# A change to a kernel

A Trainium2 kernel in raw Bass for eight cores. Each change is traced through the code before it is run; then its result is given, and at the end why.

## The inputs

From the reference program:

~~~python
D_MODEL = 1024
BATCH = 8
SEQ = 4096
DEPTH = 1
N_HEADS = 8
HEAD_DIM = 64
D_ATTN = N_HEADS * HEAD_DIM
BLOCK = 256
TOPK = 3
Q_CHUNK = 32
NUM_BUCKETS = 32
MAX_DISTANCE = 128
D_RNN = D_MODEL
RNN_BLOCKS = 16
RNN_BLOCK_DIM = D_RNN // RNN_BLOCKS
CONV_WIDTH = 4
LRU_C = 8.0
D_FF = 4 * D_MODEL
EPS = 1e-6
IN_SPLITS = (D_ATTN, D_ATTN, D_ATTN, D_RNN, D_RNN, D_MODEL, D_MODEL)
D_IN = sum(IN_SPLITS)
kernel_name = "hybrid_moba_rglru_gated_block"
def setup_inputs(seed: int = 0) -> dict:
    key = jax.random.key(seed)
    ks = jax.random.split(key, 20)
    L, D = DEPTH, D_MODEL
    nrm = lambda k, shape, s: jax.random.normal(k, shape, jnp.float32) * s
    u = jax.random.uniform(ks[13], (L, D_RNN), jnp.float32, minval=0.9, maxval=0.999)
    sa = u ** (1.0 / LRU_C)
    lam = jnp.log(sa) - jnp.log1p(-sa)
    return {
        "x": nrm(ks[0], (BATCH, SEQ, D), 1.0),
        "norm1_w": 1.0 + nrm(ks[1], (L, D), 0.02),
        "w_in": nrm(ks[2], (L, D, D_IN), D ** -0.5),
        "b_gate": nrm(ks[3], (L, 2, D), 0.1),
        "q_norm_w": 1.0 + nrm(ks[4], (L, HEAD_DIM), 0.02),
        "k_norm_w": 1.0 + nrm(ks[5], (L, HEAD_DIM), 0.02),
        "rel_bias": nrm(ks[6], (NUM_BUCKETS, N_HEADS), 0.2),
        "conv_w": nrm(ks[7], (L, CONV_WIDTH, D_RNN), CONV_WIDTH ** -0.5),
        "conv_b": nrm(ks[8], (L, D_RNN), 0.02),
        "w_rg_a": nrm(ks[9], (L, RNN_BLOCKS, RNN_BLOCK_DIM, RNN_BLOCK_DIM), RNN_BLOCK_DIM ** -0.5),
        "b_rg_a": nrm(ks[10], (L, D_RNN), 0.1),
        "w_rg_i": nrm(ks[11], (L, RNN_BLOCKS, RNN_BLOCK_DIM, RNN_BLOCK_DIM), RNN_BLOCK_DIM ** -0.5),
        "b_rg_i": nrm(ks[12], (L, D_RNN), 0.1),
        "lru_lambda": lam,
        "w_proj_attn": nrm(ks[14], (L, D_ATTN, D), D_ATTN ** -0.5),
        "w_proj_rnn": nrm(ks[15], (L, D_RNN, D), D_RNN ** -0.5),
        "w_out": nrm(ks[16], (L, D, D), D ** -0.5),
        "norm2_w": 1.0 + nrm(ks[17], (L, D), 0.02),
        "w_ff1": nrm(ks[18], (L, D, D_FF), D ** -0.5),
        "w_ff2": nrm(ks[19], (L, D_FF, D), D_FF ** -0.5),
    }
~~~

## The kernel

This version passes the check below. Parts that the changes do not touch are left out, as marked.

~~~python
import os
import math
import contextlib
import numpy as np
import ml_dtypes
import concourse.bass as bass
import concourse.mybir as mybir
from concourse.bass_utils import run_bass_kernel_spmd
F32 = mybir.dt.float32
BF16 = mybir.dt.bfloat16
AF = mybir.ActivationFunctionType
ALU = mybir.AluOpType
AX = mybir.AxisListType
S, D, NH, DH = 4096, 1024, 8, 64
DIN, DFF = 5632, 4096
NT, CH, NCH, TPC = 32, 512, 8, 4
NB = 16
EPS = 1e-6
NEG = -30000.0
NCORES = 8
class Prog:
    ENGS = ('sync', 'scalar', 'vector', 'gpsimd', 'tensor')
    LAT = 200.0
    def __init__(self):
        self.ops = []
        self.barriers = []
        self.nowaw = set()
        self.fam = []
        self.dbg = None
        self.alias = {}
        self.run = {}
        self.bind = {}
        self.pool = (5, 6, 7)
    def add(self, eng, fn, reads=(), writes=(), dsem=None, cost=100.0, nbytes=0, nowaw=False, fam=None):
        self.ops.append((eng, fn, tuple(reads), tuple(writes), dsem, float(cost), nbytes))
        self.fam.append(fam)
        if nowaw:
            self.nowaw.add(len(self.ops) - 1)
        return len(self.ops) - 1
    def barrier(self):
        self.barriers.append(len(self.ops))
# ... lines 42 to 79 left out
    def _schedule(self, deps, window):
# ... lines 81 to 89 left out
        LAT = self.LAT
# ... lines 91 to 216 left out
    def emit(self, nc, final_wait_keys=(), window=256):
# ... lines 218 to 239 left out
        def skip(j, i):
            return (ops[j][0] == 'tensor' and ops[i][0] == 'tensor'
                    and ops[j][4] is None and ops[i][4] is None)
# ... lines 243 to 272 left out
        for sname in sem_names:
            sems[sname] = stack.enter_context(nc.semaphore(sname.replace(':', '_')))
# ... lines 275 to 305 left out
                def _(e):
                    run_engine('sync', e)
                @block.scalar
                def _(e):
                    run_engine('scalar', e)
                @block.vector
                def _(e):
                    run_engine('vector', e)
                @block.gpsimd
                def _(e):
                    run_engine('gpsimd', e)
                @block.tensor
                def _(e):
                    run_engine('tensor', e)
class Late:
    def __init__(self, gid, fn):
        self.gid = gid
        self.fn = fn
        self.rep = fn(5)
        self.shape = self.rep.shape
        self.dtype = self.rep.dtype
    def __getitem__(self, k):
        return Late(self.gid, lambda b: self.fn(b)[k])
    def rearrange(self, pat, **kw):
        return Late(self.gid, lambda b: self.fn(b).rearrange(pat, **kw))
class Banks:
    def __init__(self, aps):
        self.aps = aps
    def __getitem__(self, i):
        return self.aps[i] if i < 1000 else Late(i, lambda b: self.aps[b])
class Arena:
    def __init__(self, t, nbytes):
        self.t = t
        self.cap = nbytes
        self.off = 0
    def mark(self):
        return self.off
    def reset(self, m):
        self.off = m
    def at(self, off, free_shape, dtype):
        keep, self.off = self.off, off
        v = self.alloc(free_shape, dtype)
        self.off = keep
        return v
    def alloc(self, free_shape, dtype):
        esz = 4 if dtype == F32 else 2
        nel = 1
        for s_ in free_shape:
            nel *= s_
        nbytes = nel * esz
        off = (self.off + 63) // 64 * 64
        assert off + nbytes <= self.cap, ("arena overflow", off, nbytes, self.cap)
        self.off = off + nbytes
        v = self.t[:, off // 2:(off + nbytes) // 2]
        if dtype == F32:
            v = v.bitcast(F32)
        if len(free_shape) == 2:
            v = v.rearrange("p (a b) -> p a b", a=free_shape[0], b=free_shape[1])
        elif len(free_shape) == 3:
            v = v.rearrange("p (a b c) -> p a b c", a=free_shape[0], b=free_shape[1], c=free_shape[2])
        return v
def _t5_bucket(n):
    n = np.maximum(n, 0)
    nf = np.maximum(n, 1).astype(np.float32)
    large = 16 + (np.log(nf / np.float32(16)) / np.float32(math.log(8.0)) * np.float32(16)).astype(np.int32)
    large = np.minimum(large, 31)
    return np.where(n < 16, n, large)
def _host_consts():
# ... lines 374 to 376 left out
    G = np.zeros((33, 384), np.float32)
# ... lines 378 to 386 left out
    E = np.zeros((NH, 16, S), np.float32)
# ... lines 388 to 401 left out
def build_nc(debug=False, phases=(1, 2, 3)):
    nc = bass.Bass("TRN2", target_bir_lowering=False)
    dt_in = lambda name, shape, dt=F32: nc.dram_tensor(name, list(shape), dt, kind="ExternalInput").ap()
# ... lines 405 to 415 left out
    wrga_d = dt_in("w_rg_a", [16, 64, 64])
    wrgi_d = dt_in("w_rg_i", [16, 64, 64])
    cid_d = dt_in("c_identb", [128, 128], BF16)
    cJ_d = dt_in("c_J", [128, 128], BF16)
    cG_d = dt_in("c_G", [33, 384])
    cE_d = dt_in("c_E", [NH, 16, S], BF16)
    cm_d = dt_in("c_mtab", [128, 512], BF16)
    out_d = nc.dram_tensor("out", [NCH, 8, 128, CH], F32, kind="ExternalOutput").ap()
    dram = lambda name, shape, dt=BF16: nc.dram_tensor(name, list(shape), dt, kind="Internal").ap()
    scr_w = dram("scr_w", [NH, 384])
    scr_k = dram("scr_k", [NH, 80, S])
# ... lines 427 to 437 left out
    P = Prog()
    ARENA_BYTES = 212480
    st = contextlib.ExitStack()
    with st:
        arena_t = st.enter_context(nc.sbuf_tensor("arena", [128, ARENA_BYTES // 2], BF16))
        AR = Arena(arena_t, ARENA_BYTES)
        psum_t = st.enter_context(nc.psum_tensor("bank", [128, 4096], F32))
        bankf = [psum_t[:, i * 512:(i + 1) * 512] for i in range(8)]
        bankb = Banks([b.bitcast(BF16) for b in bankf])
        bankf = Banks(bankf)
        def _fsize(ap):
            n_ = 1
            for d_ in ap.shape[1:]:
                n_ *= d_
            return n_
        def op(eng, meth, reads, writes, cost=None, **kw):
            if cost is None:
                if eng == 'tensor':
                    nmov = _fsize(kw['rhs']) if 'rhs' in kw else 128
                    cost = max(nmov, 128) / 2.4 + 6.0
                    if 'rhs' in kw and kw['rhs'].dtype == F32:
                        cost *= 5
                else:
                    ref_ap = kw.get('out', kw.get('ap', kw.get('in_')))
                    nel = _fsize(ref_ap)
                    if eng == 'scalar':
                        cost = nel * 0.8333 + (98.0 if ref_ap.dtype == BF16 else 170.0)
                        for o_ in ('scale', 'bias'):
                            if o_ in kw and not isinstance(kw[o_], float):
                                cost += 89.0
                    elif eng == 'vector':
                        f_ = 1.04
                        if meth in ('tensor_tensor', 'scalar_tensor_tensor', 'tensor_reduce'):
                            f_ = 1.08
                            if meth == 'tensor_reduce':
                                nel = _fsize(kw['in_'])
                        elif meth == 'tensor_tensor_scan':
                            f_ = 2.2
                        elif kw.get('in_', kw.get('in0', ref_ap)).dtype == BF16 and ref_ap.dtype == BF16:
                            f_ = 0.52
                        cost = nel * f_ + 145.0
                    else:
                        f_ = 2.3 if meth == 'tensor_tensor' else 1.0
                        cost = nel * f_ + 150.0
            fam = None
            if eng == 'scalar' and 'func' in kw:
                fam = {AF.Exp: 'exp', AF.Tanh: 'tanh', AF.Ln: 'ln', AF.Sqrt: 'sqrt'}.get(kw['func'])
            late = [k_ for k_ in kw if isinstance(kw[k_], Late)]
            def go(e):
                a_ = dict(kw)
                for k_ in late:
                    a_[k_] = kw[k_].fn(P.bind[kw[k_].gid])
                return getattr(e, meth)(**a_)
            return P.add(eng, go, reads, writes, cost=cost, fam=fam)
        def dma(q, out, in_, dsem, reads, writes, nowaw=False, run=2048, **kw):
            esz = 4 if in_.dtype == F32 else 2
            nb = esz * in_.shape[0] * _fsize(in_)
            i = P.add(q, lambda e, kw=kw: e.dma_start(out=out, in_=in_, **kw), reads, writes, dsem=dsem,
                      cost=(1200.0 if q == 'gpsimd' else 400.0), nbytes=nb, nowaw=nowaw)
            P.run[i] = run
            return i
        K = 1024
# ... lines 500 to 509 left out
        qkcol = AR.alloc([2], F32)
        qkw = AR.alloc([1], F32)
        ssqk = AR.alloc([2, 16], F32)
        kmsum = AR.alloc([4, 2], F32)
        kmT = AR.alloc([4, 32], BF16)
        gm = AR.alloc([NH, 16], F32)
        top8 = AR.alloc([NH, 8], F32)
        maskb = AR.alloc([NH, 16], BF16)
        wbda = AR.alloc([8, 128], BF16)
        wbdi = AR.alloc([8, 128], BF16)
        sq = AR.alloc([1024], F32)
        nsq = [sq[:, 0:512], sq[:, 512:1024]]
        nacc = [AR.alloc([CH], F32) for _ in range(2)]
        nrs = nacc[0]
        qk = [AR.alloc([512], BF16) for _ in range(2)]
        kst = AR.alloc([4, CH], BF16)
        qst = AR.alloc([4, CH], BF16)
        maskT = AR.alloc([CH], BF16)
        vst = AR.alloc([NH, TPC, 128], BF16)
        NPT = 4
        PT = [AR.alloc([1024], BF16) for _ in range(NPT)]
        NG = 6
        kg = [AR.alloc([1024], BF16) for _ in range(NG)]
        vg = [AR.alloc([1024], BF16) for _ in range(NG)]
        qb = [AR.alloc([CH], BF16) for _ in range(2)]
        oT = [AR.alloc([CH], BF16) for _ in range(2)]
        rden = AR.alloc([CH], F32)
        BT = AR.alloc([NH, 256], BF16)
        hT = AR.alloc([8, CH], BF16)
        r0 = (AR.off + 63) // 64 * 64
        AR.reset(r0)
        NR = 2
        xr, cv, cvb, rr, ii, aa, gq = [], [], [], [], [], [], []
        for _ in range(NR):
            xr.append(AR.alloc([CH + 3], F32))
            cv.append(AR.alloc([CH], F32))
            cvb.append(AR.alloc([CH], BF16))
            rr.append(AR.alloc([CH], F32))
# ... lines 548 to 551 left out
        oaT = AR.alloc([4, CH], BF16)
        t1 = AR.alloc([CH], F32)
        t2 = AR.alloc([CH], F32)
        mT = AR.alloc([8, CH], BF16)
        xres = nsq
        r1 = AR.off
        u0 = (AR.off + 63) // 64 * 64
        AR.reset(u0)
        uT = AR.alloc([32, CH], BF16)
        x1T = AR.at(u0, [8, CH], F32)
        xT = AR.at(u0 + 16 * K, [8, CH], F32)
        hX = AR.at(u0, [8, CH], BF16)
        NWS = 5
        ws = [AR.alloc([4096], BF16) for _ in range(NWS)]
        build_nc.sbuf = (AR.off, ARENA_BYTES)
        xk = lambda m: ['uT%d' % (16 + 2 * m), 'uT%d' % (17 + 2 * m)]
        x1k = lambda m: ['uT%d' % (2 * m), 'uT%d' % (2 * m + 1)]
        hTk = ['hT%d' % i for i in range(8)]
        mTk = ['mT%d' % i for i in range(8)]
        wfree = list(range(NWS))
        wused = {}
        def take(nm, img, n_):
            if nm in wused:
                return wused[nm]
            i = wfree.pop(0)
            wused[nm] = i
            dma('sync', ws[i][:, 0:n_], img, 'ld_ws%d' % i, ['im_' + nm], ['ws%d' % i])
            return i
        def done(nm):
            wfree.append(wused.pop(nm))
        AR.reset(r0)
        stg = [AR.alloc([4096], F32) for _ in range(3)]
        assert AR.off <= r1, (AR.off, r1)
        AR.reset(u0)
        tabx = AR.alloc([NH], F32)
        Gs = AR.alloc([384], F32)
        Js = AR.alloc([128], BF16)
        wrow = AR.alloc([384], BF16)
        hk = AR.alloc([8, 256], BF16)
        for i in range(16):
            P.alias['uT%d' % i] = ['tabx', 'Gs', 'Js', 'wrow', 'hk']
        stk = ['stg%d_%d' % (j, pc) for j in range(3) for pc in range(4)]
        for i in range(NR):
            for nm in ('xr', 'xrh', 'cv', 'cvb', 'rr', 'ii', 'aa', 'gq'):
                P.alias['%s%d' % (nm, i)] = stk
        for nm in ['ornT%d' % i for i in range(8)] + mTk + ['oaT', 't1', 't2']:
            P.alias[nm] = stk
        def xslot(c):
            return (x1T, x1k, 'y') if c == 1 else (xT, xk, 'x')
        def hslot(c):
            return {1: (mT, 'mT'), 2: (hX, 'uT')}.get(c, (hT, 'hT'))
        def load_xT(c, parts=1):
            xt, xkk, nm = xslot(c)
            for pc in range(parts):
                w_ = 8 // parts
                keys = [k_ for m in range(pc * w_, (pc + 1) * w_) for k_ in xkk(m)]
                dma('sync', xt[:, pc * w_:(pc + 1) * w_, :], xT_d[c][:, pc * w_:(pc + 1) * w_, :], nm + 'T%d' % pc, [], keys)
        def load_stage(j):
            for pc in range(4):
                dma('sync', stg[j][:, pc * 1024:(pc + 1) * 1024], wqkv_d[j][:, pc * 1024:(pc + 1) * 1024], 'stg%d_%d' % (j, pc), [], ['stg%d_%d' % (j, pc)])
        def conv_stage(j):
            i = wfree.pop(0)
            wused['qkv%d' % j] = i
            for pc in range(4):
                ce = ('scalar', 'vector')[pc % 2]
                op(ce, 'copy' if ce == 'scalar' else 'tensor_copy', ['stg%d_%d' % (j, pc)], ['ws%d' % i], out=ws[i][:, pc * 1024:(pc + 1) * 1024],
                   in_=stg[j][:, pc * 1024:(pc + 1) * 1024])
        def keep_stage(j):
            i = wused['qkv%d' % j]
            dma('sync', img_qkv[j], ws[i], 'iq%d' % j, ['ws%d' % i], ['im_qkv%d' % j])
        op('vector', 'memset', [], ['tabx'], ap=tabx[32:33, :], constant=NEG)
        op('vector', 'memset', [], ['onesf'], ap=onesf, constant=1.0)
        load_xT(0, 4)
        dma('gpsimd', nwc, nw_d, 'c0b', [], ['nwc'])
        dma('gpsimd', tabx[0:32, :], relb_d, 'c1a', ['tabx'], ['tabx'])
        dma('gpsimd', Gs[0:33, :], cG_d, 'c1b', [], ['Gs'])
        dma('gpsimd', Js, cJ_d, 'c1c', [], ['Js'])
        dma('sync', identb, cid_d, 'c0a', [], ['identb'])
        for j in range(3):
            load_stage(j)
        dma('gpsimd', qkcol, qk_d, 'c0e', [], ['qkcol'])
        dma('gpsimd', mtab, cm_d.rearrange("p (a b c) -> p a b c", a=2, b=16, c=16), 'c0d', [], ['mtab'])
        dma('gpsimd', scr_k[:, 64:80, :], cE_d, 'c4', [], ['kE'])
        dma('gpsimd', pvec, pvec_d.rearrange("p (t j) -> p t j", t=8, j=11), 'c0c', [], ['pvec'])
        op('tensor', 'matmul', ['tabx', 'Gs'], ['B7'], out=bankf[7][0:8, 0:384], lhsT=tabx[0:33, :], rhs=Gs[0:33, :], start=True, stop=True)
        op('vector', 'tensor_copy', ['B7'], ['wrow'], out=wrow[0:8, :], in_=bankf[7][0:8, 0:384])
        dma('gpsimd', scr_w, wrow[0:8, :], 'c2', ['wrow'], ['scr_w'])
        dma('gpsimd', hk, bass.AP(scr_w.tensor, 0, [[1, 128], [384, 8], [1, 256]]), 'c3', ['scr_w'], ['hk'])
        op('gpsimd', 'memset', [], ['vst'], ap=vst.rearrange("p a b c -> p (a b c)"), constant=1.0)
        op('vector', 'memset', [], ['kmT'], ap=kmT.rearrange("p a b -> p (a b)"), constant=0.0)
        op('vector', 'memset', [], ['halo'], ap=halo.rearrange("p a b -> p (a b)"), constant=0.0)
        op('vector', 'memset', [], ['hstate'], ap=hstate, constant=0.0)
        op('gpsimd', 'memset', [], ['wbda'], ap=wbda.rearrange("p a b -> p (a b)"), constant=0.0)
        op('gpsimd', 'memset', [], ['wbdi'], ap=wbdi.rearrange("p a b -> p (a b)"), constant=0.0)
        casts = []
        for src, img, nm, n_ in ((wrnn_d, img_rnn, 'rnn', 4), (wgat_d, img_gat, 'gat', 8), (wout_d, img_o, 'o', 2), (w1_d, img_1, 'w1_', 8), (w2_d, img_2, 'w2_', 8)):
            for i in range(n_):
                casts.append((nm + str(i), src[i][:, :, 0:512], img[i].rearrange("p (a b) -> p a b", b=512)))
        def cast_next(mark=None):
            if casts:
                nm, src, img = casts.pop(0)
                dma('gpsimd', img, src, 'im_' + nm, [mark] if mark else [], ['im_' + nm])
        gctr = [0]
        dctr = [999]
        gset = [(0, 1, 2, 3, 4, 5, 6)]
        pvset = [(4, 5)]
        def gb():
            gctr[0] += 1
            if gset[0] is None:
                dctr[0] += 1
                return dctr[0]
            return gset[0][gctr[0] % len(gset[0])]
        def norm_square(m, src, skeys):
            d_, dk = (nacc[m], 'nacc%d' % m) if m < 2 else (nsq[m % 2], 'nsq%d' % (m % 2))
            op('scalar', 'activation', skeys, [dk], out=d_, in_=src, func=AF.Square)
            if m >= 2:
                op('gpsimd' if m % 2 else 'vector', 'tensor_tensor', ['nacc%d' % (m % 2), dk], ['nacc%d' % (m % 2)], out=nacc[m % 2], in0=nacc[m % 2], in1=d_, op=ALU.add)
        def norm_stat():
            bk = gb()
            op('vector', 'tensor_tensor', ['nacc0', 'nacc1'], ['nacc0'], out=nacc[0], in0=nacc[0], in1=nacc[1], op=ALU.add)
            op('tensor', 'matmul', ['nacc0', 'onesf'], ['B%d' % bk], out=bankf[bk], lhsT=onesf, rhs=nacc[0], start=True, stop=True)
            op('scalar', 'activation', ['B%d' % bk], ['nacc0'], out=nrs, in_=bankf[bk], func=AF.Ln, scale=1.0 / D, bias=EPS)
            op('scalar', 'activation', ['nacc0'], ['nacc0'], out=nrs, in_=nrs, func=AF.Exp, scale=-0.5)
        def norm_apply(m, src, skeys, wcol, dst, dkey):
            op('vector', 'scalar_tensor_tensor', skeys + ['nacc0', 'nwc'], [dkey], out=dst, in0=src, scalar=nwc[:, wcol:wcol + 1], in1=nrs, op0=ALU.mult, op1=ALU.mult)
        def FE_norm(c, first=False):
            L = []
            if not first:
                L.append((0.1, lambda: load_xT(c)))
            for m in range(8):
                L.append((0.1, lambda m=m: norm_square(m, xslot(c)[0][:, m, :], xslot(c)[1](m))))
            L.append((2.5, norm_stat))
            return L
        def FE_apply(c):
            xt, xkk, _ = xslot(c)
            ht, hk_ = hslot(c)
            for m in range(8):
                norm_apply(m, xt[:, m, :], xkk(m), m, ht[:, m, :], hk_ + '%d' % m)
            if c:
                dma('sync', scr_h[c], ht.rearrange("p a b -> p (a b)"), 'sh' + hk_, [hk_ + '%d' % m for m in range(8)], ['scr_h%d' % c])
        fctr = [0]
        def fproj(c, tl, nm):
            ht, hk_ = hslot(c)
            bk = gb()
            w_ = wused[nm]
            for dt_ in range(8):
                op('tensor', 'matmul', [hk_ + '%d' % dt_, 'ws%d' % w_], ['B%d' % bk], out=bankf[bk], lhsT=ht[:, dt_, tl * 128:(tl + 1) * 128],
                   rhs=ws[w_][:, dt_ * 512:(dt_ + 1) * 512], start=(dt_ == 0), stop=(dt_ == 7))
            return bk
        def fnormT(bk):
            i = fctr[0] % 2
            fctr[0] += 1
            sk, qk_k, ss = 'nsq%d' % i, 'qk%d' % i, 'ss%d' % i
            op('scalar', 'activation', ['B%d' % bk], [sk], out=nsq[i], in_=bankf[bk], func=AF.Square)
            op('vector', 'tensor_reduce', [sk], [ss], out=ssqk[:, i, 0:8], in_=nsq[i].rearrange("p (a b) -> p a b", a=8, b=64), axis=AX.X, op=ALU.add)
            op('scalar', 'activation', [ss], [ss], out=ssqk[:, i, 8:16], in_=ssqk[:, i, 0:8], func=AF.Ln, scale=1.0 / DH, bias=EPS)
            op('scalar', 'activation', [ss], [ss], out=ssqk[:, i, 0:8], in_=ssqk[:, i, 8:16], func=AF.Exp, scale=-0.5)
            op('vector', 'tensor_tensor', ['B%d' % bk, ss], [qk_k], out=qk[i].rearrange("p (a b) -> p a b", a=8, b=64),
               in0=bankf[bk].rearrange("p (a b) -> p a b", a=8, b=64), in1=ssqk[:, i, 0:8].unsqueeze(2).to_broadcast([128, 8, 64]), op=ALU.mult)
            bt = gb()
            for pr in range(4):
                op('tensor', 'transpose', [qk_k, 'identb'], ['B%d' % bt], out=bankb[bt][:, pr * 128:(pr + 1) * 128], in_=qk[i][:, pr * 128:(pr + 1) * 128], identity=identb)
            return bt
        def FE_k(c, tl):
            bt = fnormT(fproj(c, tl, 'qkv1'))
            op('vector', 'tensor_scalar', ['B%d' % bt, 'qkw'], ['kst%d' % tl], out=kst[:, :, tl * 128:(tl + 1) * 128],
               in0=bankb[bt][:, 0:512].rearrange("p (a b) -> p a b", a=4, b=128), scalar1=qkw[:, 0:1], scalar2=None, op0=ALU.mult)
            if tl == 3:
                kk = ['kst%d' % i for i in range(4)]
                kd = scr_k.rearrange("(a two) p s -> two p a s", two=2)
                for two in range(2):
                    dma('sync', kd[two][0:64, :, c * CH:(c + 1) * CH], kst[two * 64:two * 64 + 64], 'sk%d' % two, kk, ['dk%d_%d' % (c, two)], run=1024)
                op('vector', 'tensor_reduce', kk, ['kmsum'], out=kmsum, in_=kst.rearrange("p a (b s) -> p a b s", b=2, s=256), axis=AX.X, op=ALU.add)
                for two in range(2):
                    op('vector', 'tensor_scalar', ['kmsum'], ['kmT%d_%d' % (c, two)], out=kmT[two * 64:two * 64 + 64, :, two * 16 + 2 * c:two * 16 + 2 * c + 2],
                       in0=kmsum[two * 64:two * 64 + 64], scalar1=1.0 / 256, scalar2=None, op0=ALU.mult)
        def FE_q(c, tl):
            b = 2 * c + tl // 2
            bt = fnormT(fproj(c, tl, 'qkv0'))
            sl = slice(tl * 128, (tl + 1) * 128)
            op('vector', 'tensor_copy', ['B%d' % bt], ['qst%d' % tl, 'fe%d_%d' % (c, tl)], out=qst[:, :, sl], in_=bankb[bt][:, 0:512].rearrange("p (a b) -> p a b", a=4, b=128))
            if b >= 3:
                bg = gb()
                gk = 'B%d' % bg
                for pr in range(4):
                    op('tensor', 'matmul', ['qst%d' % tl, 'kmT'] + ['kmT%d_%d' % (c_, t_) for c_ in range(NCH) for t_ in range(2)], [gk],
                       out=bankf[bg][:, pr * 32:(pr + 1) * 32], lhsT=qst[:, pr, sl], rhs=kmT[:, pr, :], start=True, stop=True)
                op('vector', 'tensor_tensor', [gk, 'mtab'], ['gm'], out=gm, in0=bankf[bg][:, 0:128].rearrange("p (a b) -> p a b", a=8, b=16),
                   in1=mtab[:, 0, b, :].unsqueeze(1).to_broadcast([128, 8, 16]), op=ALU.add)
                for h in range(NH):
                    op('vector', 'max', ['gm'], ['top8_%d' % h], out=top8[:, h, :], in_=gm[:, h, :])
                op('vector', 'tensor_tensor', ['gm'] + ['top8_%d' % h for h in range(NH)], ['gm'], out=gm, in0=gm,
                   in1=top8[:, :, 2:3].to_broadcast([128, 8, 16]), op=ALU.is_lt)
                op('vector', 'tensor_tensor', ['gm', 'mtab'], ['maskb'], out=maskb, in0=gm,
                   in1=mtab[:, 1, b, :].unsqueeze(1).to_broadcast([128, 8, 16]), op=ALU.mult)
            else:
                op('vector', 'tensor_copy', ['mtab'], ['maskb'], out=maskb, in_=mtab[:, 0, b, :].unsqueeze(1).to_broadcast([128, 8, 16]))
            bg = gb()
            op('tensor', 'transpose', ['maskb', 'identb'], ['B%d' % bg], out=bankb[bg][:, 0:128], in_=maskb.rearrange("p a b -> p (a b)"), identity=identb)
            op('vector', 'tensor_copy', ['B%d' % bg], ['mst%d' % tl], out=maskT[:, sl], in_=bankb[bg][:, 0:128])
            if tl == 3:
                qd = scr_q[c].rearrange("(a two) p s -> two p a s", two=2)
                for two in range(2):
                    dma('sync', qd[two][0:64], qst[two * 64:two * 64 + 64], 'sq%d' % two, ['qst%d' % i for i in range(4)], ['dq%d_%d' % (c, two)], run=1024)
                for h in range(NH):
                    dma('sync', scr_q[c][h][64:80], maskT[h * 16:(h + 1) * 16, :], 'sm%d' % h, ['mst%d' % i for i in range(4)], ['dm%d_%d' % (c, h)], run=1024)
        def FE_v(c, tl):
            bk = fproj(c, tl, 'qkv2')
            op('vector' if tl % 2 else 'scalar', 'tensor_copy' if tl % 2 else 'copy', ['B%d' % bk], ['vst%d' % tl, 'vst'] if False else ['vst%d' % tl], out=vst[:, :, tl, 0:64],
               in_=bankf[bk].rearrange("p (a b) -> p a b", a=8, b=64))
            if tl == 3:
                dma('sync', scr_v.rearrange("h p s -> p h s")[:, :, c * CH:(c + 1) * CH], vst.rearrange("p a b c -> p a (b c)"), 'sv',
                    ['vst'] + ['vst%d' % i for i in range(4)], ['dv%d' % c], run=1024)
        def FE_list(c):
            def go(j, tl):
                take('qkv%d' % j, img_qkv[j], 4096)
                (FE_q, FE_k, FE_v)[j](c, tl)
                if tl == 3 and c >= 2:
                    done('qkv%d' % j)
            return [((2.7, 2.4, 1.8)[j], lambda j=j, tl=tl: go(j, tl)) for j in (1, 0, 2) for tl in range(TPC)]
        sctr = [0]
        pctr = [0]
        uctr = [0]
        pend = []
        def scores(u):
# ... lines 777 to 785 left out
            seen = set()
            for (t, i_, col, q0, bias) in g:
                n = CH - q0
                bk = pr[i_]
                fst = i_ not in seen
                seen.add(i_)
                op('tensor', 'matmul', ['kg%d' % sl[t // 8], 'qb%d' % qs], ['B%d' % bk], out=bankf[bk][:, col:col + n],
                   lhsT=kg[sl[t // 8]][0:80, (t % 8) * 128:(t % 8 + 1) * 128], rhs=qb[qs][0:80, q0:CH], start=fst, stop=(bias is None), skip_group_check=True)
                if bias is not None:
                    bc, bw, b0 = bias
                    op('tensor', 'matmul', ['BT', 'identb'], ['B%d' % bk], out=bankf[bk][:, bc:bc + bw], lhsT=identb,
                       rhs=BT[:, h, b0:b0 + bw], start=False, stop=True, skip_group_check=True)
                used = max(used, i_ * 512 + col + n)
            op('scalar', 'activation', ['B%d' % pr[i_] for i_ in sorted(seen)], [ptk], out=pt[:, 0:used],
               in_=psum_t[:, pr[0] * 512:pr[0] * 512 + used], func=AF.Exp)
        def values(u):
# ... lines 802 to 804 left out
            pt, ptk = u['pt'], u['ptk']
            for mi, (t, i_, col, q0, bias) in enumerate(g):
                n = CH - q0
                op('tensor', 'matmul', [ptk, 'vg%d' % sl[t // 8]], [obk], out=bankf[ob][:, q0:CH], lhsT=vg[sl[t // 8]][:, (t % 8) * 128:(t % 8 + 1) * 128],
# ... lines 809 to 836 left out
        def flush():
            while pend:
                values(pend.pop(0))
        def ATT(c, h):
# ... lines 841 to 850 left out
            L = []
# ... lines 852 to 859 left out
        def ATTs(c, h0, h1):
            return [x_ for h in range(h0, h1) for x_ in ATT(c, h)]
# ... lines 862 to 888 left out
        def rnnB(c, ct):
            r_ = ct % NR
            sfx = '%d' % r_
            for (wb, wk, dst, dk, hb_) in ((wbda, 'wbda', rr[r_], 'rr' + sfx, 0), (wbdi, 'wbdi', ii[r_], 'ii' + sfx, 1)):
                bg = gb()
                op('tensor', 'matmul', ['cvb' + sfx, wk, wk + 'x'], ['B%d' % bg], out=bankf[bg], lhsT=wb[:, ct, :], rhs=cvb[r_], start=True, stop=True)
                op('scalar', 'activation', ['B%d' % bg, 'hbias'], [dk], out=dst, in_=bankf[bg], func=AF.Tanh, scale=0.5, bias=hbias[:, ct, hb_:hb_ + 1])
            op('scalar', 'activation', ['rr' + sfx, 'nsp'], ['aa' + sfx], out=aa[r_], in_=rr[r_], func=AF.Exp, scale=nsp[:, ct, 0:1], bias=nsp[:, ct, 0:1])
            op('scalar', 'activation', ['rr' + sfx, 'nsp'], ['rr' + sfx], out=rr[r_], in_=rr[r_], func=AF.Exp, scale=nsp[:, ct, 1:2], bias=nsp[:, ct, 1:2])
            op('gpsimd', 'tensor_scalar', ['rr' + sfx], ['rr' + sfx], out=rr[r_], in0=rr[r_], scalar1=1.0, scalar2=1.0, op0=ALU.min, op1=ALU.subtract)
        def rnnC(c, ct):
            r_ = ct % NR
            sfx = '%d' % r_
            op('scalar', 'activation', ['rr' + sfx], ['rr' + sfx], out=rr[r_], in_=rr[r_], func=AF.Ln, scale=-0.0625, bias=1e-30)
            op('scalar', 'activation', ['rr' + sfx], ['rr' + sfx], out=rr[r_], in_=rr[r_], func=AF.Exp, scale=0.5)
        def rnnD(c, ct):
            r_ = ct % NR
            sfx = '%d' % r_
            hh_ = xr[r_][:, 0:CH]
            op('vector', 'scalar_tensor_tensor', ['ii' + sfx, 'rr' + sfx], ['ii' + sfx], out=ii[r_], in0=ii[r_], scalar=1.0, in1=rr[r_], op0=ALU.add, op1=ALU.mult)
            op('vector', 'tensor_tensor', ['ii' + sfx, 'cv' + sfx], ['cv' + sfx], out=cv[r_], in0=ii[r_], in1=cv[r_], op=ALU.mult)
            op('vector', 'tensor_tensor_scan', ['aa' + sfx, 'cv' + sfx, 'hstate'], ['xr' + sfx, 'xrh' + sfx], out=hh_, data0=aa[r_], data1=cv[r_],
               initial=hstate[:, ct:ct + 1], op0=ALU.mult, op1=ALU.add)
            op('vector', 'tensor_copy', ['xr' + sfx], ['hstate'], out=hstate[:, ct:ct + 1], in_=xr[r_][:, CH - 1:CH])
            op('gpsimd', 'tensor_tensor', ['xr' + sfx, 'xrh' + sfx, 'gq' + sfx], ['ornT%d' % ct], out=ornT[:, ct, :], in0=hh_,
               in1=gq[r_], op=ALU.mult)
        def RNN(c):
            L = [] if c == 0 else [(0.1, lambda: dma('sync', hT.rearrange("p a b -> p (a b)"), scr_h[c], 'lh', ['scr_h%d' % c], hTk))]
# ... lines 917 to 919 left out
                def s0(p2=p2, a=a, wt=wt):
                    wt.append(take('rnn%d' % p2, img_rnn[p2], 4096))
                    rnnA(c, a, wt[0])
                def s1(p2=p2, b=b, wt=wt):
                    rnnA(c, b, wt[0])
                    done('rnn%d' % p2)
# ... lines 926 to 928 left out
        def gating(c, m):
            wt = take('gat%d' % m, img_gat[m], 28 * 128)
            wk = 'ws%d' % wt
            wv = lambda i: ws[wt][:, i * 128:(i + 1) * 128]
            def proj(i0, n_, rhs, keys):
                bk = gb()
                for kt in range(n_):
                    op('tensor', 'matmul', keys(kt) + [wk], ['B%d' % bk], out=bankf[bk], lhsT=wv(i0 + kt), rhs=rhs[:, kt, :], start=(kt == 0), stop=(kt == n_ - 1))
                return bk
            b1 = proj(0, 8, hT, lambda kt: ['hT%d' % kt])
            op('scalar', 'activation', ['B%d' % b1, 'hbias'], ['t1'], out=t1, in_=bankf[b1], func=AF.Tanh, scale=0.5, bias=hbias[:, m, 2:3])
            b3 = proj(16, 4, oaT, lambda kt: ['oaT'])
            op('vector', 'scalar_tensor_tensor', ['t1', 'B%d' % b3], ['t1'], out=t1, in0=t1, scalar=1.0, in1=bankf[b3], op0=ALU.add, op1=ALU.mult)
            b2 = proj(8, 8, hT, lambda kt: ['hT%d' % kt])
            op('scalar', 'activation', ['B%d' % b2, 'hbias'], ['t2'], out=t2, in_=bankf[b2], func=AF.Tanh, scale=0.5, bias=hbias[:, m, 3:4])
            b4 = proj(20, 8, ornT, lambda kt: ['ornT%d' % kt])
            op('vector', 'scalar_tensor_tensor', ['t2', 'B%d' % b4], ['t2'], out=t2, in0=t2, scalar=1.0, in1=bankf[b4], op0=ALU.add, op1=ALU.mult)
            op('gpsimd', 'tensor_tensor', ['t1', 't2'], ['mT%d' % m], out=mT[:, m, :], in0=t1, in1=t2, op=ALU.add)
            done('gat%d' % m)
        xctr = [0]
        def outproj(c, m):
            wt = take('o%d' % (m // 4), img_o[m // 4], 4096)
            bk = gb()
            for kt in range(8):
                i_ = (m % 4) * 8 + kt
                op('tensor', 'matmul', ['mT%d' % kt, 'ws%d' % wt], ['B%d' % bk], out=bankf[bk], lhsT=ws[wt][:, i_ * 128:(i_ + 1) * 128], rhs=mT[:, kt, :],
                   start=(kt == 0), stop=(kt == 7))
            op('vector', 'scalar_tensor_tensor', ['B%d' % bk] + x1k(m), x1k(m), out=x1T[:, m, :], in0=bankf[bk], scalar=0.5, in1=x1T[:, m, :],
               op0=ALU.mult, op1=ALU.add)
            dma('sync', scr_x[c][m], x1T[:, m, :], 'sx%d' % m, x1k(m), ['dx%d_%d' % (c, m)])
            norm_square(m, x1T[:, m, :], x1k(m))
            if m % 4 == 3:
                done('o%d' % (m // 4))
        def FEC_apply():
            for m in range(8):
                norm_apply(m, x1T[:, m, :], x1k(m), 8 + m, mT[:, m, :], 'mT%d' % m)
        def mlp1(c, f):
            wt = take('w1_%d' % (f // 4), img_1[f // 4], 4096)
            bk = gb()
            for dt_ in range(8):
                i_ = dt_ * 512 + (f % 4) * 128
                op('tensor', 'matmul', ['mT%d' % dt_, 'ws%d' % wt], ['B%d' % bk], out=bankf[bk], lhsT=ws[wt][:, i_:i_ + 128], rhs=mT[:, dt_, :],
                   start=(dt_ == 0), stop=(dt_ == 7))
            rl, rk = ((t1, 't1'), (t2, 't2'))[f % 2]
            op('scalar', 'activation', ['B%d' % bk], [rk], out=rl, in_=bankf[bk], func=AF.Relu)
            op('gpsimd' if f % 3 == 2 else 'vector', 'tensor_tensor', [rk], ['uT%d' % f], out=uT[:, f, :], in0=rl, in1=rl, op=ALU.mult)
            if f % 4 == 3:
                done('w1_%d' % (f // 4))
        def mlp2(c, m):
            wt = take('w2_%d' % m, img_2[m], 4096)
            sl = xctr[0] % 2
            xctr[0] += 1
            dma('sync', xres[sl], scr_x[c][m], 'lx%d' % sl, ['dx%d_%d' % (c, m)], ['nsq%d' % sl])
            bk = gb()
            for f in range(32):
                op('tensor', 'matmul', ['uT%d' % f, 'ws%d' % wt], ['B%d' % bk], out=bankf[bk], lhsT=ws[wt][:, f * 128:(f + 1) * 128], rhs=uT[:, f, :],
                   start=(f == 0), stop=(f == 31))
            op('vector', 'tensor_tensor', ['B%d' % bk, 'nsq%d' % sl], ['nsq%d' % sl], out=xres[sl], in0=bankf[bk], in1=xres[sl], op=ALU.add)
            dma('sync', out_d[c][m], xres[sl], 'so_%d' % sl, ['nsq%d' % sl], ['out%d_%d' % (c, m)])
            done('w2_%d' % m)
        W2F = 0.35
        def run(*lists):
            lists = [l for l in lists if l]
            tot = [sum(x_[0] for x_ in l) for l in lists]
            acc = [0.0] * len(lists)
            pos = [0] * len(lists)
            while True:
                live = [i for i in range(len(lists)) if pos[i] < len(lists[i])]
                if not live:
                    break
                i = min(live, key=lambda i: (acc[i] + 0.5 * lists[i][pos[i]][0]) / tot[i])
                w_, fn = lists[i][pos[i]]
                fn()
                acc[i] += w_
                pos[i] += 1
        op('vector', 'scalar_tensor_tensor', ['qkcol'], ['qkw'], out=qkw, in0=qkcol[:, 0:1], scalar=DH ** -0.5,
           in1=qkcol[:, 1:2], op0=ALU.mult, op1=ALU.mult)
        run(FE_norm(0, True))
        FE_apply(0)
        for j in range(3):
            conv_stage(j)
        for g in range(4):
            bk = gb()
            op('tensor', 'matmul', ['hk', 'Js'], ['B%d' % bk], out=bankf[bk], lhsT=Js, rhs=hk[:, 2 * g:2 * g + 2, :],
               start=True, stop=True)
            op('vector', 'tensor_copy', ['B%d' % bk], ['BT'], out=BT[:, 2 * g:2 * g + 2, :],
               in_=bankf[bk].rearrange("p (a b) -> p a b", a=2, b=256))
        gset[0] = (0, 1, 2, 3, 4, 5, 6)
        nx = FE_norm(1) + [(0.5, lambda: FE_apply(1))]
        L = FE_list(0)
        for i_ in range(12):
            L[i_][1]()
            if nx:
                nx.pop(0)[1]()
            if 4 <= i_ < 8:
                cast_next('fe0_%d' % (i_ - 4))
        while nx:
            nx.pop(0)[1]()
        op('scalar', 'activation', ['pvec'], ['tmp8'], out=tmp8, in_=pvec[:, :, 7], func=AF.Exp, scale=-1.0)
        op('scalar', 'activation', ['tmp8'], ['tmp8'], out=tmp8, in_=tmp8, func=AF.Ln, bias=1.0)
        op('vector', 'tensor_scalar', ['tmp8'], ['nsp'], out=nsp[:, :, 0], in0=tmp8, scalar1=-4.0, scalar2=None, op0=ALU.mult)
        op('vector', 'tensor_scalar', ['tmp8'], ['nsp'], out=nsp[:, :, 1], in0=tmp8, scalar1=-8.0, scalar2=None, op0=ALU.mult)
        for jj, src in enumerate((5, 6, 8, 9)):
            op('vector', 'tensor_scalar', ['pvec'], ['hbias'], out=hbias[:, :, jj], in0=pvec[:, :, src], scalar1=0.5, scalar2=None, op0=ALU.mult)
        for wsrc, wdst, nm in ((wrga_d, wbda, 'wbda'), (wrgi_d, wbdi, 'wbdi')):
            v = wsrc.rearrange("(t two) d e -> two d t e", two=2)
            dma('gpsimd', wdst[0:64, :, 0:64], v[0], nm, [nm], [nm])
            dma('gpsimd', wdst[64:128, :, 64:128], v[1], nm + 'x', [nm], [nm + 'x'])
        gset[0] = (6, 7, 2, 3)
        al = []
        for h in range(NH):
            al += ATT(0, h)
            if h:
                al.append((0.01, lambda h=h: cast_next('att0_%d' % (h - 1))))
        run(al, FE_norm(2) + [(0.5, lambda: FE_apply(2))] + FE_list(1) + [(0.1, lambda: [keep_stage(j) for j in range(3)])], RNN(0))
        flush()
        cast_next('att0_7')
        gset[0] = None
        pvset[0] = (4,)
# ... lines 1048 to 1050 left out
        def att_upto(frac):
            nonlocal spent
            L = []
            while units and spent + 0.5 * wts[0] <= frac * 280.0:
                c, h = units.pop(0)
                spent += wts.pop(0)
                L += ATT(c, h)
            return L
        for j in range(NCH):
            cn = j + 3
            L = [(0.1, lambda: dma('sync', oaT.rearrange("p a b -> p (a b)"), scr_o[j], 'loa', ['scr_o%d_%d' % (j, i) for i in range(4)], ['oaT']))]
            fn_ = FE_norm(cn) if cn < NCH else []
            G = []
            for m in range(8):
                G.append((6.1, lambda m=m: gating(j, m)))
                if j == 0:
                    G.append((0.01, lambda m=m: (cast_next('mT%d' % m), cast_next('mT%d' % m))))
                G += fn_[2 * m:2 * m + 2] if m < 7 else fn_[14:]
            if j == 0:
                run(L + G, FE_list(2), att_upto(0.25 / 7.0))
                L = []
            else:
                L += G
            if cn < NCH:
                L.append((0.5, lambda: FE_apply(cn)))
            L.append((0.1, lambda: dma('sync', x1T, xT_d[j], 'lx1%d' % (j % 2), [], [k_ for m in range(8) for k_ in x1k(m)])))
# ... lines 1077 to 1084 left out
            M = [(1.75, lambda f=f: mlp1(j, f)) for f in range(32)] + [(7.0, lambda m=m: mlp2(j, m)) for m in range(8)]
            if j == 0:
                while casts:
                    cast_next()
            run(att_upto((j + 1) / 7.0), M, side)
            if not units:
                flush()
        assert not casts
        P.emit(nc, final_wait_keys=['out%d_%d' % (c, m) for c in range(NCH) for m in range(8)])
        if P.dbg is not None:
            for kk, v in sorted(P.dbg.items(), key=lambda t: -t[1])[:40]:
# ... lines 1096 to 1098 left out
def _prep_inputs(inputs):
# ... lines 1100 to 1115 left out
    shared["qk_col"] = f(np.tile(np.stack([f(inputs["q_norm_w"][0]), f(inputs["k_norm_w"][0])], axis=1), (2, 1)))
# ... lines 1117 to 1125 left out
    for nm in ("w_rnn", "w_gat", "w_o", "w_1", "w_2"):
# ... lines 1127 to 1130 left out
def kernel(**inputs):
    x = np.asarray(inputs["x"], dtype=np.float32)
    shared = _prep_inputs(inputs)
    nc = build_nc()
    in_maps = []
    for i in range(NCORES):
        m = dict(shared)
        m["xT"] = np.ascontiguousarray(x[i].reshape(NCH, CH, 8, 128).transpose(0, 3, 2, 1))
        in_maps.append(m)
    res = run_bass_kernel_spmd(nc, in_maps, core_ids=list(range(NCORES)))
    outs = [np.asarray(r["out"], dtype=np.float32).transpose(0, 3, 1, 2).reshape(S, D) for r in res.results]
    return np.stack(outs, axis=0)
~~~

## The check

Each version is built for the chip and then run in the instruction-level simulator with its race detector on. The run must end, and the outputs must be finite and agree with the reference within bounds. A version can fail by a data race, a semaphore race, a deadlock, NaN or inf, wrong values, a read of memory that it has not written, or a refusal by the build. The simulator fills memory that was never written with NaN and refuses most reads of bytes that still belong to an earlier tile.

## Change 1, to the kernel above

~~~diff
--- before.py
+++ after.py
@@ -527,7 +527,9 @@
         maskT = AR.alloc([CH], BF16)
         vst = AR.alloc([NH, TPC, 128], BF16)
         NPT = 4
+        pt0 = (AR.off + 63) // 64 * 64
         PT = [AR.alloc([1024], BF16) for _ in range(NPT)]
+        hk = AR.at(pt0, [8, 256], BF16)
         NG = 6
         kg = [AR.alloc([1024], BF16) for _ in range(NG)]
         vg = [AR.alloc([1024], BF16) for _ in range(NG)]
@@ -535,6 +537,7 @@
         oT = [AR.alloc([CH], BF16) for _ in range(2)]
         rden = AR.alloc([CH], F32)
         BT = AR.alloc([NH, 256], BF16)
+        Js = AR.at(pt0 + 4096, [128], BF16)
         hT = AR.alloc([8, CH], BF16)
         r0 = (AR.off + 63) // 64 * 64
         AR.reset(r0)
@@ -585,11 +588,9 @@
         AR.reset(u0)
         tabx = AR.alloc([NH], F32)
         Gs = AR.alloc([384], F32)
-        Js = AR.alloc([128], BF16)
         wrow = AR.alloc([384], BF16)
-        hk = AR.alloc([8, 256], BF16)
         for i in range(16):
-            P.alias['uT%d' % i] = ['tabx', 'Gs', 'Js', 'wrow', 'hk']
+            P.alias['uT%d' % i] = ['tabx', 'Gs', 'wrow']
         stk = ['stg%d_%d' % (j, pc) for j in range(3) for pc in range(4)]
         for i in range(NR):
             for nm in ('xr', 'xrh', 'cv', 'cvb', 'rr', 'ii', 'aa', 'gq'):
@@ -625,24 +626,27 @@
         dma('gpsimd', nwc, nw_d, 'c0b', [], ['nwc'])
         dma('gpsimd', tabx[0:32, :], relb_d, 'c1a', ['tabx'], ['tabx'])
         dma('gpsimd', Gs[0:33, :], cG_d, 'c1b', [], ['Gs'])
-        dma('gpsimd', Js, cJ_d, 'c1c', [], ['Js'])
+        dma('gpsimd', Js, cJ_d, 'c1c', [], ['PT2'])
         dma('sync', identb, cid_d, 'c0a', [], ['identb'])
         for j in range(3):
             load_stage(j)
         dma('gpsimd', qkcol, qk_d, 'c0e', [], ['qkcol'])
         dma('gpsimd', mtab, cm_d.rearrange("p (a b c) -> p a b c", a=2, b=16, c=16), 'c0d', [], ['mtab'])
-        dma('gpsimd', scr_k[:, 64:80, :], cE_d, 'c4', [], ['kE'])
         dma('gpsimd', pvec, pvec_d.rearrange("p (t j) -> p t j", t=8, j=11), 'c0c', [], ['pvec'])
         op('tensor', 'matmul', ['tabx', 'Gs'], ['B7'], out=bankf[7][0:8, 0:384], lhsT=tabx[0:33, :], rhs=Gs[0:33, :], start=True, stop=True)
         op('vector', 'tensor_copy', ['B7'], ['wrow'], out=wrow[0:8, :], in_=bankf[7][0:8, 0:384])
-        dma('gpsimd', scr_w, wrow[0:8, :], 'c2', ['wrow'], ['scr_w'])
-        dma('gpsimd', hk, bass.AP(scr_w.tensor, 0, [[1, 128], [384, 8], [1, 256]]), 'c3', ['scr_w'], ['hk'])
+        op('gpsimd', 'memset', [], ['wbda'], ap=wbda.rearrange("p a b -> p (a b)"), constant=0.0)
+        op('gpsimd', 'memset', [], ['wbdi'], ap=wbdi.rearrange("p a b -> p (a b)"), constant=0.0)
         op('gpsimd', 'memset', [], ['vst'], ap=vst.rearrange("p a b c -> p (a b c)"), constant=1.0)
         op('vector', 'memset', [], ['kmT'], ap=kmT.rearrange("p a b -> p (a b)"), constant=0.0)
         op('vector', 'memset', [], ['halo'], ap=halo.rearrange("p a b -> p (a b)"), constant=0.0)
         op('vector', 'memset', [], ['hstate'], ap=hstate, constant=0.0)
-        op('gpsimd', 'memset', [], ['wbda'], ap=wbda.rearrange("p a b -> p (a b)"), constant=0.0)
-        op('gpsimd', 'memset', [], ['wbdi'], ap=wbdi.rearrange("p a b -> p (a b)"), constant=0.0)
+        for wsrc, wdst, nm in ((wrga_d, wbda, 'wbda'), (wrgi_d, wbdi, 'wbdi')):
+            v = wsrc.rearrange("(t two) d e -> two d t e", two=2)
+            dma('gpsimd', wdst[0:64, :, 0:64], v[0], nm, [nm], [nm])
+            dma('gpsimd', wdst[64:128, :, 64:128], v[1], nm + 'x', [nm], [nm + 'x'])
+        dma('gpsimd', scr_w, wrow[0:8, :], 'c2', ['wrow'], ['scr_w'])
+        dma('gpsimd', scr_k[:, 64:80, :], cE_d, 'c4', ['wrow'], ['kE'])
         casts = []
         for src, img, nm, n_ in ((wrnn_d, img_rnn, 'rnn', 4), (wgat_d, img_gat, 'gat', 8), (wout_d, img_o, 'o', 2), (w1_d, img_1, 'w1_', 8), (w2_d, img_2, 'w2_', 8)):
             for i in range(n_):
@@ -661,11 +665,11 @@
                 dctr[0] += 1
                 return dctr[0]
             return gset[0][gctr[0] % len(gset[0])]
-        def norm_square(m, src, skeys):
+        def norm_square(m, src, skeys, alone=False):
             d_, dk = (nacc[m], 'nacc%d' % m) if m < 2 else (nsq[m % 2], 'nsq%d' % (m % 2))
             op('scalar', 'activation', skeys, [dk], out=d_, in_=src, func=AF.Square)
             if m >= 2:
-                op('gpsimd' if m % 2 else 'vector', 'tensor_tensor', ['nacc%d' % (m % 2), dk], ['nacc%d' % (m % 2)], out=nacc[m % 2], in0=nacc[m % 2], in1=d_, op=ALU.add)
+                op('gpsimd' if m % 2 and not alone else 'vector', 'tensor_tensor', ['nacc%d' % (m % 2), dk], ['nacc%d' % (m % 2)], out=nacc[m % 2], in0=nacc[m % 2], in1=d_, op=ALU.add)
         def norm_stat():
             bk = gb()
             op('vector', 'tensor_tensor', ['nacc0', 'nacc1'], ['nacc0'], out=nacc[0], in0=nacc[0], in1=nacc[1], op=ALU.add)
@@ -679,7 +683,7 @@
             if not first:
                 L.append((0.1, lambda: load_xT(c)))
             for m in range(8):
-                L.append((0.1, lambda m=m: norm_square(m, xslot(c)[0][:, m, :], xslot(c)[1](m))))
+                L.append((0.1, lambda m=m: norm_square(m, xslot(c)[0][:, m, :], xslot(c)[1](m), c <= 1)))
             L.append((2.5, norm_stat))
             return L
         def FE_apply(c):
@@ -714,7 +718,7 @@
             return bt
         def FE_k(c, tl):
             bt = fnormT(fproj(c, tl, 'qkv1'))
-            op('vector', 'tensor_scalar', ['B%d' % bt, 'qkw'], ['kst%d' % tl], out=kst[:, :, tl * 128:(tl + 1) * 128],
+            op('vector', 'tensor_scalar', ['B%d' % bt, 'qkw'], ['kst%d' % tl] + (['kf0'] if c + tl == 0 else []), out=kst[:, :, tl * 128:(tl + 1) * 128],
                in0=bankb[bt][:, 0:512].rearrange("p (a b) -> p a b", a=4, b=128), scalar1=qkw[:, 0:1], scalar2=None, op0=ALU.mult)
             if tl == 3:
                 kk = ['kst%d' % i for i in range(4)]
@@ -943,7 +947,7 @@
             op('scalar', 'activation', ['B%d' % b2, 'hbias'], ['t2'], out=t2, in_=bankf[b2], func=AF.Tanh, scale=0.5, bias=hbias[:, m, 3:4])
             b4 = proj(20, 8, ornT, lambda kt: ['ornT%d' % kt])
             op('vector', 'scalar_tensor_tensor', ['t2', 'B%d' % b4], ['t2'], out=t2, in0=t2, scalar=1.0, in1=bankf[b4], op0=ALU.add, op1=ALU.mult)
-            op('gpsimd', 'tensor_tensor', ['t1', 't2'], ['mT%d' % m], out=mT[:, m, :], in0=t1, in1=t2, op=ALU.add)
+            op('gpsimd', 'tensor_tensor', ['t1', 't2'], ['mT%d' % m, 'gm%d_%d' % (c, m)], out=mT[:, m, :], in0=t1, in1=t2, op=ALU.add)
             done('gat%d' % m)
         xctr = [0]
         def outproj(c, m):
@@ -1007,12 +1011,13 @@
         FE_apply(0)
         for j in range(3):
             conv_stage(j)
-        for g in range(4):
-            bk = gb()
-            op('tensor', 'matmul', ['hk', 'Js'], ['B%d' % bk], out=bankf[bk], lhsT=Js, rhs=hk[:, 2 * g:2 * g + 2, :],
-               start=True, stop=True)
-            op('vector', 'tensor_copy', ['B%d' % bk], ['BT'], out=BT[:, 2 * g:2 * g + 2, :],
-               in_=bankf[bk].rearrange("p (a b) -> p a b", a=2, b=256))
+        def flip():
+            for g in range(4):
+                bk = gb()
+                op('tensor', 'matmul', ['PT0', 'PT1', 'PT2'], ['B%d' % bk], out=bankf[bk], lhsT=Js, rhs=hk[:, 2 * g:2 * g + 2, :],
+                   start=True, stop=True)
+                op('vector', 'tensor_copy', ['B%d' % bk], ['BT'], out=BT[:, 2 * g:2 * g + 2, :],
+                   in_=bankf[bk].rearrange("p (a b) -> p a b", a=2, b=256))
         gset[0] = (0, 1, 2, 3, 4, 5, 6)
         nx = FE_norm(1) + [(0.5, lambda: FE_apply(1))]
         L = FE_list(0)
@@ -1020,8 +1025,15 @@
             L[i_][1]()
             if nx:
                 nx.pop(0)[1]()
+            if i_ == 1:
+                dma('gpsimd', hk, bass.AP(scr_w.tensor, 0, [[1, 128], [384, 8], [1, 256]]), 'c3', ['scr_w'], ['PT0', 'PT1'])
+                for _ in range(4):
+                    cast_next('kf0')
             if 4 <= i_ < 8:
                 cast_next('fe0_%d' % (i_ - 4))
+                cast_next('fe0_%d' % (i_ - 4))
+            if i_ == 8:
+                flip()
         while nx:
             nx.pop(0)[1]()
         op('scalar', 'activation', ['pvec'], ['tmp8'], out=tmp8, in_=pvec[:, :, 7], func=AF.Exp, scale=-1.0)
@@ -1030,10 +1042,6 @@
         op('vector', 'tensor_scalar', ['tmp8'], ['nsp'], out=nsp[:, :, 1], in0=tmp8, scalar1=-8.0, scalar2=None, op0=ALU.mult)
         for jj, src in enumerate((5, 6, 8, 9)):
             op('vector', 'tensor_scalar', ['pvec'], ['hbias'], out=hbias[:, :, jj], in0=pvec[:, :, src], scalar1=0.5, scalar2=None, op0=ALU.mult)
-        for wsrc, wdst, nm in ((wrga_d, wbda, 'wbda'), (wrgi_d, wbdi, 'wbdi')):
-            v = wsrc.rearrange("(t two) d e -> two d t e", two=2)
-            dma('gpsimd', wdst[0:64, :, 0:64], v[0], nm, [nm], [nm])
-            dma('gpsimd', wdst[64:128, :, 64:128], v[1], nm + 'x', [nm], [nm + 'x'])
         gset[0] = (6, 7, 2, 3)
         al = []
         for h in range(NH):
@@ -1064,7 +1072,7 @@
             for m in range(8):
                 G.append((6.1, lambda m=m: gating(j, m)))
                 if j == 0:
-                    G.append((0.01, lambda m=m: (cast_next('mT%d' % m), cast_next('mT%d' % m))))
+                    G.append((0.01, lambda m=m: (cast_next('gm0_%d' % m), cast_next('gm0_%d' % m))))
                 G += fn_[2 * m:2 * m + 2] if m < 7 else fn_[14:]
             if j == 0:
                 run(L + G, FE_list(2), att_upto(0.25 / 7.0))
~~~

### Trace

1. The hunks in order.
- Allocation: `pt0` is taken before `PT`. `hk` becomes a view at `pt0`, and `Js` a view at `pt0 + 4096`.
- Setup region: `Js` and `hk` leave the area at `u0`, and the `uT` alias list shrinks to `tabx`, `Gs`, `wrow`.
- Prologue: the `Js` load writes key `PT2`. The `wbda`/`wbdi` memsets and loads move up. `c2` and `c4` move down, `c4` gains a read of `wrow`, and `c3` leaves.
- `norm_square`: an `alone` flag sends odd-m adds to vector for c <= 1.
- `FE_k`: writes an extra key `kf0` at c = 0, tl = 0.
- `gating`: writes an extra key `gm%d_%d`.
- The BT flip becomes `flip()`, called after trip 8. `c3` and four casts are issued at trip 1, and two casts per trip at 4 to 7.
- The later `wbda`/`wbdi` loads are removed. The marks of the j = 0 casts become `gm0_%d`.

2. Addresses. `pt0` is rounded to 64, as `alloc` rounds, so PT0 starts at `pt0`. Each PT is 1024 × 2 = 2048 bytes, a multiple of 64, so the four lie at +0, +2048, +4096 and +6144. `hk` is 8 × 256 × 2 = 4096 bytes, exactly PT0 and PT1. `Js` is 256 bytes at +4096, inside PT2. `at` restores `self.off`, so `kg`, `hT`, `r0` and `u0` do not move, and no space is added.

3. Can the `at` call for `Js`, made after `BT`, disturb `hT`? It does `keep, self.off = self.off, off` and then `self.off = keep`. `hT` is placed as before.

4. Who writes `hk` and `Js` before `flip` reads them? `dma('gpsimd', Js, cJ_d, 'c1c', [], ['PT2'])` fills all 128 partitions and 128 columns. `c3` fills [128, 8, 256] under `['PT0', 'PT1']`. Its last source index is 127 + 7·384 + 255 = 3070, inside the 3072 elements of `scr_w`. The matmul reads `['PT0', 'PT1', 'PT2']`, so both loads are named. The old names `hk` and `Js` have no remaining printed reader as keys.

5. Is `scr_w` complete before `c3`? The `c2` DMA now follows the memsets and the wbda loads, but is still added before the FE trips. It reads `wrow` and writes `scr_w`; `c3` reads `scr_w` and is added at `i_ == 1`. The Trainium skill's DMA page says a shared queue does not order one DMA's write before another's read and that the completion semaphore does. The `scr_w` key names that dependency, and `c2` has its own semaphore name.

6. PT reuse. Attention writes `pt[:, 0:used]` by Exp after `flip` in program order: `flip` runs at trip 8 and `ATT(0, h)` is built after the loop. Is the key of `pt` the same string as `PT0`? The line that sets `u['ptk']` is left out, so this is not settled here. As partial printed support, `scores` reads `BT` when a bias exists, `BT` is written by copies of flip's banks, and flip's matmuls precede those copies. Nothing printed contradicts the name.

7. The `uT` alias. Without `hk` and `Js`, the region at `u0` holds `tabx` (32 bytes), `Gs` (1536) and `wrow` (768). `load_xT(1)` writes `x1T`, whose keys are uT0 to uT15, at trip 0. `c2` now comes later than before but still precedes trip 0, and it reads `wrow`, which stays in the alias list. The same covers `c4`, which reads `wrow` only as a mark. Were `hk` still at `u0`, `c3` at trip 1 would land on `x1T`; it has moved to PT.

8. `wbda` and `wbdi`. The memset writes `wbda`; load one has reads and writes `[nm]`; load two reads `[nm]`, so it follows load one and through it the memset, then writes `wbdax`. Columns 0:64 on partitions 0–63 and 64:128 on partitions 64–127 receive the weights, and the rest keep zeros. `rnnB` reads both `wk` and `wk + 'x'`. `wrga_d` is defined at the top. The cast from fp32 to bf16 is issued from gpsimd, which the skill's DMA page requires. The moved loop rebinds `v` and `nm`, and the cast loop rebinds `nm` afterwards; the printed functions use their own.

9. `kE`. `c4` writes rows 64:80 of `scr_k`, while `FE_k` stores rows 0:64, which are disjoint. The reader of `kE` is in left-out lines, but `c4` still precedes all of them in program order under the same key.

10. Casts. `kf0` is written by the `tensor_scalar` of `FE_k(0, 0)` at trip 0 and first read at trip 1. In `c + tl == 0` only that call qualifies. `fe0_0` to `fe0_3` are written by `FE_q` at trips 4 to 7, before `cast_next` in the same trip. Counting: 30 casts in all, 4 + 8 = 12 by trip 7, 7 + 1 in attention make 20, and ten of the sixteen calls at j = 0 use the rest. An empty list is guarded by `if casts`. The first 12 are rnn0–3 and gat0–7, all before `take('rnn0')` in `RNN(0)`. Each cast has its own semaphore name, `im_` plus its name. o0 and o1 follow in attention; w1 and w2 end before `mlp1` and `mlp2`.

11. The gating mark. `gating(0, m)` writes `gm0_m`, and the lambda after it in `G` reads it. Does this collide with key `gm` of the top-k step? The strings `gm0_0` and `gm` differ. The real output is still written under `mT%d`, so `outproj` keeps its dependency.

12. `alone`. `nacc[1] += nsq` on vector takes two SBUF fp32 inputs on all 128 partitions, both starting in quadrant 0, so the skill's VectorE rule on different quadrants does not apply. Keys `nacc1` and `nsq1` are unchanged; `fnormT`, which shares `nsq`, uses those same keys. The lambda binds `m`, and `c` is the function's argument. `outproj` uses the default.

13. PSUM in `flip`. At trip 8, after `FE_v(0, 0)`, `gb()` rotates over banks 0–6. Each matmul outputs 2 × 256 = 512 fp32, one bank, with start and stop in one instruction. Is a bank still open there? `fproj` and `fnormT` emit their groups whole, and copies name `B%d`, so a new start comes after the former reader. The `BT` copies read 2 × 256 fp32 and write bf16 to SBUF, which is legal. Four calls fill heads 0–1, 2–3, 4–5 and 6–7 before `gset` changes.

14. Can the order wait in a ring? `c2` on gpsimd waits for `wrow`, which needs the B7 matmul, which needs `c1a` and `c1b`, earlier on gpsimd. `c3` waits only for `c2`. The casts at trip 1 wait for `FE_k(0, 0)`, which needs `xT`, `nwc`, `qkcol` and the sync-loaded stages; the gpsimd loads of `nwc` and `qkcol` are earlier, and the c = 0 norm adds no longer use gpsimd. `c3` precedes those casts. Each of these reads has its writer earlier in program order, so these dependencies form no cycle.

15. Weighing. No fault follows from printed lines. The riskiest new access is the use of PT0–PT2 for `hk` and `Js`. It is closed on the setup side by `['PT0', 'PT1', 'PT2']` in the flip matmul; on the attention side it depends on a key whose spelling is left out, though the `BT` reads give partial support. The forecast is a pass.

Verdict before the run: it passes the check (chance of passing: 88 in 100).

### Result

The version failed with a data race.

~~~text
RaceCondition: Single-core race (core 0)
WRITE(arena) without proper synchronization with prior op WRITE(arena) which is Pool instruction #14, but this WRITE is only synchronized with Pool instructions through #4.
Prior Instruction I-12052 :  PL Memset out=[dt.bfloat16@arena_set+13920:[[106240, 128], [1, 4096]]] mode=Const constant=16256  update:S[e_gpsimd]++1
Current Instruction I-2883 : ACT TensorCopy out=[dt.bfloat16@arena_set+13920:[[106240, 128], [512, 8], [1, 64]]] in=[dt.float32@bank_set+512:[[4096, 128], [1, 512]]]  update:S[e_scalar]++1
~~~

## Trying a fix

Pool instruction #14 is the memset of all 4096 elements of `vst`; its constant 16256 is bf16 1.0. The ACT write starts at the same offset, 13920, with 8 heads at step 512 and 64 columns from bank 1: the copy of an `FE_v` call with tl = 0. That op reads only `B%d` and writes `vst0`; the memset's key is `vst`, so no key joins them. Before, the odd adds of `norm_square` ran on gpsimd behind the memset, likely ordering later ACT work after it through `nacc1`; `alone` took them to vector for c <= 1. The repair can name the memset at each copy, whichever engine feeds the norm. A read of `vst` does so without serialising the copies. The `kmT` slices have the same slip against `kmT`.

~~~diff
--- before.py
+++ after.py
@@ -728,5 +728,5 @@
                 op('vector', 'tensor_reduce', kk, ['kmsum'], out=kmsum, in_=kst.rearrange("p a (b s) -> p a b s", b=2, s=256), axis=AX.X, op=ALU.add)
                 for two in range(2):
-                    op('vector', 'tensor_scalar', ['kmsum'], ['kmT%d_%d' % (c, two)], out=kmT[two * 64:two * 64 + 64, :, two * 16 + 2 * c:two * 16 + 2 * c + 2],
+                    op('vector', 'tensor_scalar', ['kmsum', 'kmT'], ['kmT%d_%d' % (c, two)], out=kmT[two * 64:two * 64 + 64, :, two * 16 + 2 * c:two * 16 + 2 * c + 2],
                        in0=kmsum[two * 64:two * 64 + 64], scalar1=1.0 / 256, scalar2=None, op0=ALU.mult)
         def FE_q(c, tl):
@@ -762,5 +762,5 @@
         def FE_v(c, tl):
             bk = fproj(c, tl, 'qkv2')
-            op('vector' if tl % 2 else 'scalar', 'tensor_copy' if tl % 2 else 'copy', ['B%d' % bk], ['vst%d' % tl, 'vst'] if False else ['vst%d' % tl], out=vst[:, :, tl, 0:64],
+            op('vector' if tl % 2 else 'scalar', 'tensor_copy' if tl % 2 else 'copy', ['B%d' % bk, 'vst'], ['vst%d' % tl], out=vst[:, :, tl, 0:64],
                in_=bankf[bk].rearrange("p (a b) -> p a b", a=8, b=64))
             if tl == 3:
~~~

Each copy into `vst`, on scalar or vector, now has a true dependency on the Pool memset, and the `kmT` slices on theirs. Both memsets come earlier in program order and have no later writer under those keys, so no cycle and no space are added. What remains is a second fault behind the first: another order that the gpsimd norm adds gave by chance, or the left-out spelling of the attention key over `hk` and `Js`. Chance of passing: 85 in 100.

The patched version passed the check.

The run confirms that naming `vst` in the copies' reads closes the reported race. The patched version was not run on a chip. The patch cures the fault: each copy now waits for the fill, and only the chance of a copy before the fill is given up. The `kmT` hunk was not tested alone, so the run does not prove that it was needed. That the odd adds gave the earlier order rests on the left-out `_schedule`, as the try's "likely" says.

## Why change 1 failed

`Prog` is given keys, aliases and barriers to order ops by, and engines synchronize only through semaphores, as the Trainium skill's architecture page states. Two writes of the same bytes by different engines, under keys that nothing declared joins, are therefore ordered only if waits made for other ops happen to order them, whatever the program order; a read of the fill's key makes the order a declared dependency. The rule comes from the code and the message.

The same gap stands in the kernel before change 1. What protected it there was likely incidental, a wait on Pool for a later instruction. A chip has the same unordered writes; a late memset would put 1.0 over V. That outcome is not run.

The trace in hindsight. No step visited the `vst` fill. Step 1 noted that the `wbda`/`wbdi` memsets and loads "move up" and step 12 closed `alone` on quadrants and keys, yet neither asked which Pool waits went away with the gpsimd adds. Step 14 even recorded that "the c = 0 norm adds no longer use gpsimd" and used it only for cycles. Comparing `[], ['vst']` with the dead `if False` branch in `FE_v` would have shown two writers with no common key; the store's `['vst'] + [...]` orders the DMA, not the copies ahead of it. Step 15's "No fault follows from printed lines" is therefore false.

Step 14 also says that "`c3` precedes those casts"; no printed key joins the two, and the lines of `_schedule` are left out.

To carry over. When a change moves an engine's instructions elsewhere or reorders its memsets, list every fill on that engine and check that each later writer of those bytes names the fill's key or is ordered after the fill by other declared dependencies, since a wait for another instruction may have been the only protection.
